# A change to a kernel

A Trainium2 kernel in raw Bass. Each change is traced through the code before it is run; then its result is given, and at the end why.

## The inputs

From the reference program:

~~~python
D_MODEL = 1024
BATCH = 1
SEQ = 256
DEPTH = 2
GRID_W = 64
CTX_LEN = 256
N_EVEN = (DEPTH + 1) // 2
N_ODD = DEPTH // 2
EPS = 1e-6
ROPE_HEAD_DIM = 64
ROPE_FREQS = ROPE_HEAD_DIM // 4
ROPE_BASE = 10000.0
SC_WIDTH = D_MODEL // 2
DA_HEADS = 4
DA_HEAD_DIM = ROPE_HEAD_DIM
DA_V_DIM = 2 * DA_HEAD_DIM
DA_QK_WIDTH = DA_HEADS * 2 * DA_HEAD_DIM
DA_WIDTH = DA_HEADS * DA_V_DIM
Q_BLOCK = 128
EVEN_SPLITS = (SC_WIDTH, 2 * SC_WIDTH, 3 * SC_WIDTH, 3 * SC_WIDTH + DA_QK_WIDTH, 3 * SC_WIDTH + 2 * DA_QK_WIDTH)
EVEN_IN = 3 * SC_WIDTH + 2 * DA_QK_WIDTH + DA_WIDTH
EVEN_OUT = SC_WIDTH + DA_WIDTH
POOL_WINDOWS = (2, 4, 8, 16)
POOL_RADII = tuple(w // 2 for w in POOL_WINDOWS)
POOL_GROUPS = 4
POOL_WIDTH = D_MODEL // 2
POOL_GROUP_DIM = POOL_WIDTH // POOL_GROUPS
RET_HEADS = 4
RET_QK_DIM = ROPE_HEAD_DIM
RET_V_DIM = 2 * RET_QK_DIM
RET_QK_WIDTH = RET_HEADS * RET_QK_DIM
RET_WIDTH = RET_HEADS * RET_V_DIM
RET_CHUNK = 128
ODD_OUT = POOL_WIDTH + RET_WIDTH
TOP_K = 4
def setup_inputs(seed=0):
    out = dict(first_inputs(seed))
    for name, value in second_inputs(seed + 1).items():
        if name != "x":
            out[name + "_2"] = value
    return out
def setup_inputs(seed=0):
    import zlib
    import numpy as np
    out = dict(_drawn_inputs(seed))
    spreads = {}
    factors = {'da_q_norm': 5.52,
     'da_k_norm': 4.811,
     'da_lq1': 7.666,
     'da_lk1': 8.0,
     'da_lq2': 6.449,
     'da_lk2': 8.0,
     'da_subln_g': 2.728,
     'pool_scale': 3.641,
     'ret_gn_g': 6.269,
     'ffn_conv_b': 8.0,
     'g_post_mix_2': 2.937,
     'attn_norm_w_2': 2.945,
     'hgrn_lb_2': 3.703,
     'hgrn_norm_w_2': 6.402,
     'g_post_ffn_2': 4.393,
     'b_router_2': 4.231,
     'b_gu_2': 8.0,
     'b_down_2': 8.0}
    for name, (base, spread) in spreads.items():
        noise = np.random.default_rng([zlib.crc32(name.encode()), seed]).standard_normal(out[name].shape)
        drawn = base * np.exp(spread * noise) if base else spread * noise
        out[name] = __import__('jax').numpy.asarray(drawn.astype(out[name].dtype))
    for name, factor in factors.items():
        out[name] = (out[name] * factor).astype(out[name].dtype)
    return out
~~~

## The kernel

This version passes the check below. Parts that the changes do not touch are left out, as marked.

~~~python
from contextlib import ExitStack
import numpy as np
import concourse.bass as bass
from concourse import mybir
ALU = mybir.AluOpType
ACT = mybir.ActivationFunctionType
AX = mybir.AxisListType
F32 = mybir.dt.float32
I32 = mybir.dt.int32
P = 128
D = 1024
DC = D // P
S = 256
# ... lines 14 to 18 left out
NE = 32
CAP = 64
MAXB = S * 4 // CAP + NE
RING = 12
LIGHTS = 5
NARROW = 7
# ... lines 25 to 30 stand in the diff
       ("pscale", 4), ("decf", 4), ("decb", 4), ("gng", 1),
       ("fcw_0", 66), ("fcw_1", 66), ("fcb_0", 22), ("fcb_1", 22),
       ("gpm", 8), ("gqm", 8), ("anw", 4), ("hnw", 4), ("gpf", 8), ("gqf", 8),
       ("bgu", 512), ("bdn", 256)]
TAB = [("ones", 256), ("eps", 1), ("ident", 128), ("bd64", 128), ("rot", 128), ("cos", 256), ("sin", 256),
       ("tri", 128), ("hmask", 128), ("rbase", 256), ("iota", 2 * CAP), ("bidx", MAXB + 1),
       ("hreset", 256), ("fold4", NE), ("fold", 64)]
# ... lines 38 to 83 left out
def program(nc, xin, vec, tab, late, brouter, mod_w, ev_w_in, ev_w_out, od_w_in, od_w_out, pool_w,
            ffn_w_up, ffn_w_down, w_ada, w_in2, w_out2, w_router, w_gu, w_down, out):
    with ExitStack() as ctx:
        def sb(name, shape, dt=F32):
            return ctx.enter_context(nc.sbuf_tensor(name, shape, dt))
        def sem(name):
            return ctx.enter_context(nc.semaphore(name))
        wring = sb("wring", [P, RING, SLOT])
        xT = sb("xT", [P, DC, T2])
        hT = sb("hT", [P, DC, T2])
        big = sb("big", [P, 24, T2])
# ... lines 95 to 101 left out
        sm = sb("sm", [P, 128])
        brow = sb("brow", [1, NE])
        rows = sb("rows", [P, 2, 256])
        topi = sb("topi", [P, 8], mybir.dt.uint32)
# ... lines 106 to 109 left out
        ends = routes[:, 2 * (MAXB + 1) + NE:2 * (MAXB + 1) + 2 * NE]
        total = routes[0:1, 2 * (MAXB + 1) + 2 * NE:2 * (MAXB + 1) + 2 * NE + 1]
        bank = [ctx.enter_context(nc.psum_tensor(f"bank{i}", [P, 512], F32)) for i in range(8)]
# ... lines 113 to 117 left out
        def C(name, a=0, b=None):
            at, n = TOFF[name]
            return tabs[:, at + a:at + (n if b is None else b)]
        ident, ones, bd64, rotm = C("ident"), C("ones", 0, P), C("bd64"), C("rot")
# ... lines 122 to 134 left out
        bank_full = [sem(f"bank_full{i}") for i in range(8)]
        bank_free = [sem(f"bank_free{i}") for i in range(8)]
        w_full = [sem(f"w_full{i}") for i in range(RING)]
        w_used = sem("w_used")
        names = {}
        def G(name):
            if name not in names:
                names[name] = sem(name)
            return names[name]
        turn = {}
        turns = [0] * 8
# ... lines 146 to 156 left out
        def full(eng, key):
            b, n = turn[key]
            eng.wait_ge(bank_full[b], n + 1)
            return bank[b]
        def freed(eng, key):
            b, n = turn[key]
            eng.wait_ge(bank_free[b], n + 1)
        def release(ins, key):
            ins.then_inc(bank_free[turn[key][0]], 1)
# ... lines 166 to 211 left out
        def DECAY(h):
            return sm[:, 64 + 8 * h:72 + 8 * h]
        H2 = big[:, 0:4, :].rearrange("p a b -> p (a b)").rearrange("p (t d) -> p t d", t=2)
        XS = big[:, 4, :]
        XG = big[:, 5, :]
        XN = big[:, 20, :]
        IDS = big[:, 14, 2 * NE + 4:2 * NE + 6]
        PACE = big[0:1, 14, 2 * NE + 6:2 * NE + 7]
        ITOK = rows.rearrange("p a b -> p (a b)")[:, 512 - CAP:512].bitcast(I32)
        GL = big[:, 6, :]
# ... lines 222 to 227 left out
        SEL = big[:, 12, S:S + 2 * CAP].rearrange("p (t s) -> p t s", t=2)
        SGS = big[:, 23, 0:4 * CAP].rearrange("p (t s) -> p t s", t=2)
        OH = big[:, 23, 4 * CAP:6 * CAP].rearrange("p (l s) -> p l s", l=2)
        BG = tmp[:, 1, :]
        BD = tmp[:, 2, 0:S]
        GT = tmp[:, 4, 0:S]
# ... lines 234 to 241 stand in the diff
        routed = big[0:NE, 15, 0:ROUTE]
        extra, light, blocks, past, lights, key, scratch, before, fewer = [
            big[:, 14, P + NE * i:P + NE * i + NE] for i in range(9)]
        span = big[0:NE, 15, ROUTE:ROUTE + MAXB + 1]
        own = [big[0:NE, 15, 300 + i:301 + i] for i in range(7)]
        ratio = [big[:, 15, 310 + i:311 + i] for i in range(3)]
        LP = GL[:, 0:S]
        pgain = sm[:, 112:120]
# ... lines 250 to 257 left out
        for i in range(NPAIR + 1):
            for name in (("first", "t4", "t2", "t1", "b21", "t3") if i == 0 else
                         ("first", "b22", "t2", "t1", "b21", "t3", "t4")):
# ... lines 261 to 279 left out
        MOE = {}
# ... lines 281 to 285 left out
        def _(pe):
            pending = [0]
            def mm(o, l, r, start, stop, inc=None):
                ins = pe.matmul(o, l, r, start=start, stop=stop, skip_group_check=True)
                if inc is not None:
                    ins.then_inc(inc, 1)
                elif pending[0]:
                    ins.then_inc(w_used, 1)
                    pending[0] -= 1
                return ins
            def claim(key, b=None):
                if b is None:
                    b = ringbank[0] % 4
                    ringbank[0] += 1
                turn[key] = (b, turns[b])
                if turns[b]:
                    pe.wait_ge(bank_free[b], turns[b])
                turns[b] += 1
                return bank[b], bank_full[b]
# ... lines 305 to 309 left out
            def done():
                pending[0] += 1
            def stat(key, mat, srcs, waits):
# ... lines 313 to 345 left out
            def modulation(m, part):
                w = (mod_w[0], mod_w[1], w_ada[0])[m].rearrange("(p t) n -> p t n", t=8)
                bk, fl = claim(("mr", m, part), 7)
                for s in range(4):
                    ws = slot((w[:, 2 * s:2 * s + 2, D * part:D * part + D], 2048)).rearrange("p (k n) -> p k n", k=2)
                    for k in range(2):
                        t = 2 * s + k
                        for g in range(4):
                            mm(bk[32 * g:32 * g + 32, 0:256], cs[:, t, :], ws[:, k, 256 * g:256 * g + 256],
                               t == 0, t == 7, fl if t == 7 and g == 3 else None)
                    done()
# ... lines 357 to 369 left out
            def turn_rows(m, part):
                freed(pe, ("mr", m, part))
                bk, fl = claim(("mod", m, part), 6 if m == 0 or (m == 1 and part % 2 == 0) else 7)
                for i in range(2):
                    ins = pe.transpose(bk[:, P * i:P * i + P], rows[:, part % 2, P * i:P * i + P], ident)
                ins.then_inc(fl, 1)
            def project(keys, src, n, T, wait=True, first=0, tok0=0):
# ... lines 377 to 414 left out
            def ffn_seven(l, T):
                n, half = 1 + 2 * l, T // 2
                norm(n)
                own = {}
# ... lines 419 to 435 left out
                for i in range(NPAIR):
                    x0, x1, y0, y1 = pair_banks(i, half)
                    if i < 2:
                        for b in range(4 * i, 4 * i + 4):
                            if turns[b]:
                                pe.wait_ge(bank_free[b], turns[b])
# ... lines 442 to 587 left out
            for h in range(4):
                stat(("os", h), ones, [hT[:, h, :]], lambda i: pe.wait_ge(G("o_squared"), h + 1))
# ... lines 590 to 603 left out
            for i in range(4):
                key = ("rk", i) if i < 2 else ("rq", i - 2)
# ... lines 606 to 757 left out
            for h in range(4):
                stat(("or2", h), ones, [hT[:, 4 + h, 0:S]], lambda i: freed(pe, ("or", h)))
            contract("wo2", w_out2[0], CAT2, S, lambda k: pe.wait_ge(G("cat2"), k + 1))
            stat("post", ones, [hT[:, c, 0:S] for c in range(DC)], lambda c: freed(pe, ("wo2", c)))
            modulation(2, 5)
            pe.wait_ge(G("late_params"), 32)
            bk, fl = claim("bg")
            for i in range(4):
                for q in range(4):
                    ins = mm(bk[NE * q:NE * q + NE, P * i:P * i + P], V("bgu")[:, 4 * q + i::16], ident, i == 0, i == 3)
            ins.then_inc(fl, 1)
            bk, fl = claim("bd")
            for i in range(2):
# ... lines 771 to 778 stand in the diff
                hwait(5, k)
# ... lines 780 to 788 stand in the diff
                    for i in range(4):
# ... lines 790 to 806 stand in the diff
                place()
            def wslot(s, e):
# ... lines 809 to 820 stand in the diff
            def gather(sels, inc):
                pe.wait_ge(G("m_sel"), sels)
                for tt in range(2):
                    for i in range(2):
                        last = tt == 1 and i == 1
                        xmm(halves(bank[7], i), SEL[:, tt, :], H2[:, tt, T2 * i:T2 * i + T2], tt == 0, tt == 1,
                            G("m_rows") if last else inc if (tt == 0 and i == 0) else None)
            def flip(dst, src, n, inc):
                for c in range(n):
                    ins = pe.transpose(dst[:, P * c:P * c + P], src[:, P * c:P * c + P], ident)
                ins.then_inc(inc, 1)
            def turn_act(hf):
                for c in (2 * hf, 2 * hf + 1):
                    at = 256 * (c // 2) + c % 2
                    ins = pe.transpose(bank[6 + c // 2][:, P * c:P * c + P], AV[:, at:at + 255:2], ident)
                    if c % 2:
                        ins.then_inc(G("m_at"), 1)
            def token_ids(sels, inc):
                pe.wait_ge(G("m_sel"), sels)
# ... lines 840 to 849 stand in the diff
                    for q in range(4):
                        inc = None
                        if t == 7 and q % 2:
                            inc = G("m_glu") if q == 1 else G("m_lin")
                        elif t < 7 and q == 3:
                            inc = G("moe_used")
                        elif t == 0 and q == 0:
                            inc = first
                        xmm(halves(bank[4 + q // 2], q % 2), kchunk(XG, t), ws[:, T2 * q:T2 * q + T2], False, t == 7, inc)
            def down(e, n, ss=range(4)):
                for s in ss:
# ... lines 861 to 863 left out
                    for j in range(2):
                        k = 2 * s + j
                        for i in range(2):
                            last = j == 1 and i == 1
                            xmm(halves(bank[6], i), kchunk(AC, k), ws[:, j, T2 * i:T2 * i + T2], k == 0, k == 7,
                                (G("m_y") if s == 3 else G("moe_used")) if last else None)
            def scatter(inc=None, halfway=None):
                for c4 in range(4):
                    if c4 == 2 and halfway:
                        halfway()
                    for i in range(2):
# ... lines 875 to 897 stand in the diff
                for r in range(4):
                    ins = mm(bk[NE * r:NE * r + NE, P * tt:P * tt + P], gate[:, tt, :], ident, tt == 0, tt == 1)
            ins.then_inc(fl, 1)
            pe.wait_ge(G("tables"), 1)
            nblk = pe.value_load(total, min_val=NE, max_val=MAXB - 1)
            gather(2, G("moe_used"))
            freed(pe, "bd")
            freed(pe, "gt")
            accs = [claim(("acc", r), r)[0] for r in range(4)]
            for i in range(2):
                for r in range(4):
                    of = slice(NE * r, NE * r + NE)
                    xmm(accs[r][:, S * i:S * i + S], BD[of, P * i:P * i + P], GT[of, :], i == 0, True)
# ... lines 911 to 913 left out
            flip(bank[7], XS, 4, G("m_x"))
            pe.wait_ge(G("m_xg"), 2)
            turn_act(1)
            pe.wait_ge(G("m_lin_in"), 1)
            pe.wait_ge(G("m_oh"), 2)
# ... lines 919 to 922 left out
            with pe.Fori(1, nblk) as b:
                e = pe.value_load(itab[0:1, 1, bass.ds(b, 1)], min_val=0, max_val=NE - 1)
                pe.wait_ge(G("m_xg"), b + 1)
                gate_up(range(2), e, G("moe_used"))
                pe.wait_ge(G("m_gs"), b)
                flip(bank[7], SGS.rearrange("p t s -> p (t s)"), 2, G("m_gt"))
                gate_up(range(2, 8), e)
                pe.wait_ge(G("m_sgt"), b)
                token_ids(b + 3, G("moe_used"))
                def banks_read():
                    pe.wait_ge(G("m_oh"), b + 2)
# ... lines 934 to 936 left out
                bias()
# ... lines 938 to 942 left out
            pe.wait_ge(G("m_xg"), nblk + 1)
            pe.wait_ge(G("m_gs"), nblk)
            flip(bank[7], SGS.rearrange("p t s -> p (t s)"), 2, G("m_gt"))
            pe.wait_ge(G("m_sgt"), nblk)
# ... lines 947 to 955 stand in the diff
        @block.scalar
        def _(act):
            chain = [0]
            def link(ins):
                chain[0] += 1
                ins.then_inc(G("act_chain"), 1)
                act.wait_ge(G("act_chain"), chain[0])
            def A(o, i, f, **kw):
                return act.activation(o, i, f, **kw)
            def rstd(key, o, n, width):
                bk = full(act, key)
                r = A(o, bk[:, 0:width], ACT.Ln, scale=1.0 / n, bias=C("eps"))
                release(r, key)
                freed(act, key)
                return A(o, o, ACT.Exp, scale=-0.5)
            def logs():
                act.preload_act_table_set("natural_log_exp_and_others")
            def norm_root(n, ready):
                m, part, T = NORM[n]
                if n in (0, 2, 4):
                    logs()
                for c in range(DC):
                    ready(c)
                    A(hT[:, c, 0:T], xT[:, c, 0:T], ACT.Square).then_inc(G("x_squared"), 1)
# ... lines 980 to 996 left out
            def ffn_seven(l, T):
                half = T // 2
                for i in range(NPAIR + 1):
                    if i < NPAIR:
                        act.wait_ge(G(f"st_prod{l}"), PRODUCTS[i, "first"])
                        if i >= 2:
                            act.wait_ge(G(f"st_c22{l}"), i - 1)
                        A(PART[i % 2][0][:, 0:half], pair_banks(i, half)[0], ACT.Copy).then_inc(G(f"st_p1{l}"), 1)
                    jj = (i - 1) // 2
                    if i % 2:
                        act.wait_ge(G(f"st_out{l}"), i)
                        act.wait_ge(G(f"st_c11{l}"), i)
                        for c in range(2):
# ... lines 1010 to 1012 left out
                            A(tmp[:, j % 4, 0:T], COUT[0][:, c, 0:T], ACT.Identity, scale=V1(f"fcw_{l}", FC + j),
                              bias=V1(f"fcb_{l}", j)).then_inc(G(f"ffn_mid{l}"), 1)
                    if i < NPAIR:
# ... lines 1016 to 1021 left out
                        A(COUT[i % 2][:, 0, 0:half], pair_banks(i, half)[0], ACT.Copy).then_inc(G(f"st_c11{l}"), 1)
# ... lines 1023 to 1046 left out
            act.dma_start(brow[:, :], brouter).then_inc(G("router_in"), 16)
# ... lines 1048 to 1071 left out
            def exps(u):
# ... lines 1073 to 1077 left out
                for m in range(2):
                    bk = full(act, ("s", u, m))
                    release(A(tmp[:, 2 * (u % 2) + m, 0:w], bk[:, 0:w], ACT.Exp, scale=0.125,
                              bias=sm[:, 8 + 8 * (u % 2) + m:9 + 8 * (u % 2) + m],
# ... lines 1082 to 1120 left out
            act.dma_start(xT[:, 2:DC, S:T2], late.rearrange("p (k s) -> p k s", s=S)).then_inc(G("late_loaded"), 16)
            link(A(sm[:, 24:32], vecs[:, VOFF["decf"][0]:VOFF["decf"][0] + 8], ACT.Exp))
            link(A(sm[:, 24:32], sm[:, 24:32], ACT.Copy, scale=-1.0))
            def decay(h):
# ... lines 1125 to 1129 left out
                A(EXPB, DISTB, ACT.Exp, scale=sm[:, 28 + h:29 + h]).then_inc(G("decays"), 1)
# ... lines 1131 to 1164 left out
            A(sm[:, 32:36], sm[:, 32:36], ACT.Sigmoid).then_inc(G("lb"), 1)
# ... lines 1166 to 1184 left out
            for h in range(4):
# ... lines 1186 to 1189 left out
                A(CAT2[4 + h], CAT2[4 + h], ACT.Exp, scale=-1.0).then_inc(G("exp_b"), 1)
# ... lines 1191 to 1195 left out
            def a_exp(u):
# ... lines 1197 to 1200 left out
                for i in range(len(hs)):
                    ins = A(tmp[:, u % 4, w * i:w * i + w], tmp[:, u % 4, w * i:w * i + w], ACT.Exp,
                            bias=st[:, i:i + 1], accum_out=st[:, 4 + i:5 + i])
# ... lines 1204 to 1260 left out
            for c in range(DC):
                bk = full(act, ("wo2", c))
                A(Y2[c], bk[:, 0:S], ACT.Copy, scale=pgain[:, c:c + 1])
# ... lines 1264 to 1266 left out
            bk = full(act, "bg")
            release(A(BG, bk[:, :], ACT.Copy), "bg")
            bk = full(act, "bd")
            release(A(BD, bk[:, 0:S], ACT.Copy), "bd")
            norm(5, lambda c: act.wait_ge(G("x_mixed"), c + 1))
            bk = full(act, "lp")
            release(A(LP, bk[:, 0:S], ACT.Copy), "lp")
            def take_h2(tt):
                for g in range(2):
# ... lines 1276 to 1285 stand in the diff
            def take_columns(n):
                act.wait_ge(G("m_xn"), n - 2)
                act.wait_ge(G("m_lin"), n - 1)
                A(XG, XN, ACT.Copy).then_inc(G("m_xg"), 1)
# ... lines 1290 to 1292 left out
            def take_act(n):
                for hf in range(2):
                    act.wait_ge(G("m_at"), 2 * n + hf - 1)
                    A(AC[:, S * hf:S * hf + S], bank[6 + hf][:, S * hf:S * hf + S], ACT.Copy).then_inc(G("m_ac"), 1)
            def take_g(n):
# ... lines 1298 to 1303 stand in the diff
            nblk = act.value_load(total, min_val=NE, max_val=MAXB - 1)
            sig(1)
            take_rows_x(2)
            take_act(1)
            with act.Fori(1, nblk) as b:
                take_g(b)
# ... lines 1310 to 1323 stand in the diff
            v = dve
            def link(ins):
                chain[0] += 1
                ins.then_inc(G("dve_chain"), 1)
                dve.wait_ge(G("dve_chain"), chain[0])
            def TT(o, a, b, op):
                return v.tensor_tensor(o, a, b, op)
            def TS(o, a, s1, s2, op0, op1=None):
                return v.tensor_scalar(o, a, s1, s2, op0, op1) if op1 is not None else v.tensor_scalar(o, a, s1, None, op0)
            def STT(o, a, s1, b, op0, op1):
                return v.scalar_tensor_tensor(o, a, s1, b, op0, op1)
            MUL, ADD, SUB = ALU.mult, ALU.add, ALU.subtract
            def modulation(m, part):
                w = 2 if m < 2 else 1
                key = ("mod", m, part)
                bk = full(dve, key)
                mv = modv[:, m, 8 * part:8 * part + 8, :].rearrange("p (g i) w -> p g i w", i=2)
                bs = V(f"mod_b{m}", 8 * part, 8 * part + 8).rearrange("p (g i) -> p g i", i=2)
                tr = bk[:, 0:256].rearrange("p (i g w) -> p g i w", i=2, g=4)
                for x in range(w):
                    ins = TT(mv[:, :, :, x], tr[:, :, :, 2 if m == 2 else x], bs, ADD)
                release(ins, key)
                if part % 3 == 1:
                    freed(dve, key)
                    gain = (("n1_0", "n2_0"), ("n1_1", "n2_1"), ("gpm", "gpf"))[m][part // 3]
                    STT(gsc[:, 2 * m + part // 3, :, 0:w], modv[:, m, 8 * part:8 * part + 8, 0:w], 1.0,
                        V(gain).unsqueeze(2).to_broadcast([P, DC, w]), ADD, MUL).then_inc(G("gsc"), 1)
            def norm(n):
                T = NORM[n][2]
                dve.wait_ge(G("rstd"), n + 1)
                for c in range(DC):
                    TT(hT[:, c, 0:T], xT[:, c, 0:T], tmp[:, 0, 0:T], MUL).then_inc(G("x_scaled"), 1)
# ... lines 1356 to 1501 left out
            TT(sm[0:64, 1:2], V("lq2")[0:64], V("lk2")[0:64], MUL).then_inc(G("lam_prod"), 1)
            TT(sm[:, 32:36], V("hlb", 0, 4), V("hlb", 4, 8), SUB).then_inc(G("lb_diff"), 1)
# ... lines 1504 to 1510 left out
            TS(sm[:, 4:5], sm[:, 2:3], sm[:, 3:4], LAM0, SUB, ADD).then_inc(G("lam"), 1)
# ... lines 1512 to 1529 left out
            def att_max(u):
# ... lines 1531 to 1537 left out
                TS(sm[:, o:o + 2], sm[:, o + 6:o + 8], -0.125, None, MUL).then_inc(G("att_max"), 1)
            def att_p(u):
# ... lines 1540 to 1547 left out
                STT(e0, e0, sm[:, o + 4:o + 5], e1, MUL, SUB).then_inc(G("att_p"), 1)
# ... lines 1549 to 1619 left out
                link(v.tensor_tensor_scan(cs_, C("ones"), RCAT[g], 0.0, MUL, ADD))
# ... lines 1621 to 1649 left out
            TS(sm[:, 36:40], sm[:, 32:36], -1.0, 1.0, MUL, ADD).then_inc(G("lb_rest"), 1)
            norm(4)
            dve.wait_ge(G("lb_rest"), 1)
            for h in range(4):
                freed(dve, ("frg", h))
                TS(KD[h], KE[h], sm[:, 36 + h:37 + h], sm[:, 32 + h:33 + h], MUL, ADD).then_inc(G("forget"), 1)
# ... lines 1656 to 1666 left out
            def gates(h):
# ... lines 1668 to 1672 left out
                TS(sm[:, 120:121], sm[:, 32:33], 1.0, None, MUL).then_inc(G("g_ready"), 1)
# ... lines 1674 to 1686 left out
            def a_p(u):
# ... lines 1688 to 1693 left out
                TT(t, t, st[:, 0:n].unsqueeze(2).to_broadcast([P, n, w]), MUL).then_inc(G("a_p"), 1)
            def hgrn_states(h):
# ... lines 1696 to 1714 left out
                TS(sm[:, 121:122], sm[:, 32:33], 1.0, None, MUL).then_inc(G("states"), 1)
# ... lines 1716 to 1737 left out
            for c in range(4):
                dve.wait_ge(G("as_rstd"), c + 1)
                STT(CAT2[c], OA[c], V1("anw", c), tmp[:, 4 + c // 2, S * (c % 2):S * (c % 2) + S], MUL,
                    MUL).then_inc(G("cat2"), 1)
            for h in range(4):
                dve.wait_ge(G("or_rstd"), h + 1)
                link(STT(OR[h], OR[h], V1("hnw", h), tmp[:, h // 2, S * (h % 2):S * (h % 2) + S], MUL, MUL))
                freed(dve, ("grg", h))
                TT(CAT2[4 + h], OR[h], GR[h], MUL).then_inc(G("cat2"), 1)
            dve.wait_ge(G("post_rstd"), 1)
# ... lines 1748 to 1773 stand in the diff
                freed(dve, ("rank", tt))
                link(TS(posn[:, tt, :], posn[:, tt, :], -1000.0, None, ADD))
# ... lines 1776 to 1789 stand in the diff
                ins = STT(extra, bk[:, 0:NE], float(CAP * i), extra, ALU.is_gt, ADD)
                if i == 2:
                    link(ins)
            release(ins, "count")
            freed(dve, "count")
            TS(light, extra, 0.0, None, ALU.is_equal)
            v.tensor_tensor_scan(past, C("ones", 0, NE), extra, 0.0, MUL, ADD)
            link(TS(blocks, extra, 1.0, None, ADD))
            link(v.tensor_tensor_scan(lights, C("ones", 0, NE), light, 0.0, MUL, ADD))
            TS(ratio[0], past[:, NE - 1:NE], 1.0, None, ALU.max)
            link(TS(ratio[1], lights[:, NE - 1:NE], 1.0, None, ALU.max))
            link(TS(ratio[2], ratio[0], float(LIGHTS), ratio[1], MUL, ALU.min))
# ... lines 1802 to 1808 stand in the diff
            link(v.tensor_tensor_reduce(out=scratch[mine, :], in0=blocks[mine, :], in1=C("ident", 0, NE)[mine, :],
                                        scale=1.0, scalar=0.0, op0=MUL, op1=ADD, accum_out=blocks_own))
            STT(before[mine, :], key[mine, :], key_own, blocks[mine, :], ALU.is_lt, MUL)
            link(TS(fewer[mine, :], key[mine, :], key_own, None, ALU.is_lt))
            v.tensor_reduce(start_own, before[mine, :], AX.X, ADD)
            link(v.tensor_reduce(place_own, fewer[mine, :], AX.X, ADD))
            TS(total, past[0:1, NE - 1:NE], float(NE), None, ADD)
            TS(last_own, start_own, blocks_own, -1.0, ADD, ADD)
            TT(end_own, start_own, blocks_own, ADD)
            bidx = C("bidx")[mine, :]
            link(TS(span, bidx, start_own, None, ALU.is_ge))
            link(STT(span, bidx, end_own, span, ALU.is_ge, ALU.subtract))
            M1 = MAXB + 1
            TS(routed[:, 0:M1], span, minus_p[mine, :], None, MUL)
            TS(routed[:, M1:2 * M1], span, place_own, -1.0, MUL, MUL)
            TS(routed[:, 2 * M1:2 * M1 + NE], place_of[mine, :], place_own, p_own, ALU.is_equal, MUL)
# ... lines 1825 to 1832 stand in the diff
            freed(dve, "tab")
            TS(sm[:, 124:125], sm[:, 32:33], 1.0, None, MUL).then_inc(G("tables"), 1)
            for tt in range(2):
                dve.wait_ge(G("gate_exp"), tt + 1)
                link(v.tensor_tensor_reduce(out=gate[:, tt, :], in0=rt[:, 32 * tt:32 * tt + 32], in1=msk[:, tt, :],
                                            scale=1.0, scalar=0.0, op0=MUL, op1=ADD,
                                            accum_out=sm[:, 106 + tt:107 + tt]))
                link(v.reciprocal(sm[:, 108 + tt:109 + tt], sm[:, 106 + tt:107 + tt]))
                link(TS(gate[:, tt, :], gate[:, tt, :], sm[:, 108 + tt:109 + tt], None, MUL))
            TS(sm[:, 125:126], sm[:, 32:33], 1.0, None, MUL).then_inc(G("gates"), 1)
            def select(e, b):
                for tt in range(2):
                    ins = TS(SEL[:, tt, :], C("iota", 0, CAP), offt[:, bass.ds(b, 1)], posn[:, tt, bass.ds(e, 1)], ADD,
                             ALU.is_equal)
                ins.then_inc(G("m_sel"), 1)
            def one_hot(e):
                one = C("fold").rearrange("p (l e) -> p l e", l=2)[:, :, bass.ds(e, 1)]
                v.tensor_copy(OH, one.to_broadcast([P, 2, CAP])).then_inc(G("m_oh"), 1)
            def gselect(e, b, n):
                for tt in range(2):
                    ins = TS(SGS[:, tt, :], C("iota"), offt[:, bass.ds(b, 1)], posn[:, tt, bass.ds(e, 1)], ADD,
# ... lines 1854 to 1859 left out
            def take_x(n):
                dve.wait_ge(G("m_x"), n)
                v.tensor_copy(XG, bank[7][:, :]).then_inc(G("m_xg"), 1)
            def activate(n, e):
                dve.wait_ge(G("m_glu"), n)
                TS(GL, bank[4][:, :], 7.0, None, ALU.min).then_inc(G("m_glu_in"), 1)
                one_hot(e)
                dve.wait_ge(G("m_lin"), n)
                TS(LI, bank[5][:, :], 7.0, -7.0, ALU.min, ALU.max).then_inc(G("m_lin_in"), 1)
                dve.wait_ge(G("m_glu_in"), n)
                dve.wait_ge(G("m_lin_in"), n)
                STT(LI, LI, 1.0, GL, ADD, MUL).then_inc(G("m_prod"), 1)
# ... lines 1872 to 1874 left out
            def take_ids(n, held):
# ... lines 1876 to 1878 left out
                v.tensor_copy(ITOK[0:1, :], bank[7][0:1, 0:CAP]).then_inc(G("m_tok"), 1)
            def take_y(n):
                dve.wait_ge(G("m_y"), n)
                v.tensor_copy(YK, bank[6][:, :]).then_inc(G("m_yk"), 1)
            dve.wait_ge(G("tables"), 1)
            nblk = dve.value_load(total, min_val=NE, max_val=MAXB - 1)
            e1 = dve.value_load(itab[0:1, 0, 1:2], min_val=0, max_val=NE - 1)
            select(e1, 1)
            activate(1, e1)
            e2 = dve.value_load(itab[0:1, 0, 2:3], min_val=0, max_val=NE - 1)
# ... lines 1889 to 1892 left out
            with dve.Fori(1, nblk) as b:
                ep = dve.value_load(itab[0:1, 0, bass.ds(b - 1, 1)], min_val=0, max_val=NE - 1)
                en = dve.value_load(itab[0:1, 0, bass.ds(b + 1, 1)], min_val=0, max_val=NE - 1)
                es = dve.value_load(itab[0:1, 0, bass.ds(b + 2, 1)], min_val=0, max_val=NE - 1)
# ... lines 1897 to 1900 left out
                activate(b + 1, en)
                take_ids(b + 2, b)
            fgain = sm[:, 112:120]
            TT(fgain, V("gqf"), modv[:, 2, 40:48, 0], MUL)
# ... lines 1905 to 1918 stand in the diff
                    TT(xT[:, c, 0:S], xT[:, c, 0:S], YF[c], ADD).then_inc(G("x_last"), 1)
        @block.gpsimd
        def _(pool):
            def sum_squares(n):
# ... lines 1923 to 1929 left out
            def norm_affine(n):
                m, part, T = NORM[n]
                pool.wait_ge(G("gsc"), n + 1)
                for c in (1, 5):
                    pool.wait_ge(G("x_scaled"), DC * n + c + 1)
                    for hf in range(T // S):
                        ins = pool.tensor_scalar(hT[:, c, S * hf:S * hf + S], hT[:, c, S * hf:S * hf + S],
                                                 gsc[:, n, c, hf:hf + 1], modv[:, m, 8 * part + c, hf:hf + 1],
# ... lines 1938 to 1946 left out
            nblk = pool.value_load(total, min_val=NE, max_val=MAXB - 1)
            with pool.Fori(1, nblk) as b:
                pool.wait_ge(G("m_tok"), b)
                pool.wait_ge(G("m_xg"), b + 1)
                pool.tensor_tensor(PACE, IDS[0:1, 0:1], IDS[0:1, 1:2], ALU.add)
                for g in range(CAP // 16):
                    _, toks = nc.values_load_multi_w_load_instructions(
                        ITOK[0:1, 16 * g:16 * g + 16], engines=[pool.engine], min_val=0, max_val=S - 1,
                        skip_runtime_bounds_check_because="each is 0 or the number of one token, below S")
                    for i, t in enumerate(toks):
# ... lines 1957 to 1963 stand in the diff
        def _(sp):
            sp.dma_start(xT[:, :, :], xin).then_inc(G("x_loaded"), 16)
            n0 = MOE["slot0"]
            def load(n, src, w):
                i = places[n][0]
                sp.dma_start(wring[:, i, 0:w] if len(src.shape) == 2 else
                             wring[:, i, 0:w].rearrange("p (k n) -> p k n", k=src.shape[1]),
                             src).then_inc(w_full[i], 16)
            def wait_free(n):
                i, uses, last = places[n]
                if last >= 0:
                    sp.wait_ge(w_used, min(last + 1, n))
                if last == PAIR_SLOT["back", 0]:
                    for part in range(5):
                        full(sp, ("mr", 1, part))
                if last == PAIR_SLOT["back", 1]:
                    full(sp, ("mr", 2, 1))
                    full(sp, ("mr", 2, 2))
            def load_mod(n):
                m, part = SUMMED[n // 8]
                t = n % 8
                if n == 0:
                    sp.wait_ge(w_used, PAIR_SLOT["free"])
                if n == 8:
                    sp.wait_ge(G("st_prod0"), PRODUCTS[NPAIR - 1, "b22"])
                    sp.wait_ge(G("st_out0"), NPAIR)
                if n == 48:
                    sp.wait_ge(G("st_prod1"), PRODUCTS[NPAIR - 1, "b22"])
                    sp.wait_ge(G("st_out1"), NPAIR)
                if n >= 3:
                    sp.wait_ge(G("mod_acc"), summed[n - 2])
                w = (mod_w[0], mod_w[1], w_ada[0])[m].rearrange("(p t) n -> p t n", t=8)
                sp.dma_start(mod_tile(n), w[:, t, D * part:D * part + D]).then_inc(G(f"modw_in{n % 3}"), 16)
# ... lines 1997 to 2000 left out
            for n, (src, w) in enumerate(stream):
                wait_free(n)
                load(n, src, w)
                for k in beside.get(n, ()):
                    load_mod(k)
            def expert(s, e):
                if s < GUC:
                    return w_gu[0, e, P * s:P * s + P, :]
                return w_down[0, e, 256 * (s - GUC):256 * (s - GUC) + 256, :].rearrange("(p j) n -> p j n", p=P)
            for s in range(RING):
# ... lines 2011 to 2017 stand in the diff
                    sp.wait_ge(G("moe_used"), done * RING + (s + 1))
                    src = (w_gu[0, bass.ds(e, 1), P * s:P * s + P, :].rearrange("a p n -> p (a n)") if s < GUC else
# ... lines 2020 to 2027 stand in the diff
    return np.asarray(a).reshape(-1, P).T
def kernel(**inputs):
    import concourse.bacc as _bacc
    from concourse.bass_utils import run_bass_kernel_spmd as _run
# ... lines 2032 to 2068 left out
~~~

## The check

Each version is built for the chip and then run in the instruction-level simulator with its race detector on. The run must end, and the outputs must be finite and agree with the reference within bounds. A version can fail by a data race, a semaphore race, a deadlock, NaN or inf, wrong values, a read of memory that it has not written, or a refusal by the build. The simulator fills memory that was never written with NaN and refuses most reads of bytes that still belong to an earlier tile.

## Change 1, to the kernel above

~~~diff
--- before.py
+++ after.py
@@ -25,6 +25,7 @@
 SLOT = 2048
 GUC = 8
 HC = 32
+NEVER = -3.0e38
 VEC = [("cin", 16), ("c2", 8), ("mod_b0", 48), ("n1_0", 8), ("n2_0", 8), ("scw", 12), ("qg", 1), ("kg", 1),
        ("lq1", 1), ("lk1", 1), ("lq2", 1), ("lk2", 1), ("subln", 1), ("hlb", 8),
        ("mod_b1", 48), ("mod_b2", 48), ("n1_1", 8), ("n2_1", 8),
@@ -234,8 +235,8 @@
         posn = big[:, 13, 0:64].rearrange("p (t e) -> p t e", t=2)
         gate = big[:, 13, 64:128].rearrange("p (t e) -> p t e", t=2)
         offt = big[:, 13, 128:128 + MAXB + 1]
-        lg = big[:, 13, 192:256].rearrange("p (t e) -> p t e", t=2)
-        lr = big[:, 13, 256:320].rearrange("p (t e) -> p t e", t=2)
+        lg = big[:, 13, 192:264].rearrange("p (t e) -> p t e", t=2)
+        left = big[:, 15, 320:392].rearrange("p (t e) -> p t e", t=2)
         msk = big[:, 13, 320:384].rearrange("p (t e) -> p t e", t=2)
         rt = big[:, 13, 416:512]
         ROUTE = 3 * (MAXB + 1) + 2 * NE
@@ -771,8 +772,27 @@
                 for r in range(4):
                     ins = mm(bk[NE * r:NE * r + NE, P * i:P * i + P], V("bdn")[:, 2 * r + i::8], ident, i == 0, i == 1)
             ins.then_inc(fl, 1)
+            def xmm(o, l, r, start, stop, inc=None):
+                ins = pe.matmul(o, l, r, start=start, stop=stop, skip_group_check=True)
+                if inc is not None:
+                    ins.then_inc(inc, 1)
+            def halves(bk, i):
+                return bk[CAP * i:CAP * i + CAP, :]
+            def bias():
+                for hf, i in ((0, 0), (1, 1), (0, 1), (1, 0)):
+                    rows_of = slice(64 * hf, 64 * hf + 64)
+                    xmm(halves(bank[4 + hf], i), OH[rows_of, i, :], BG[rows_of, :], True, False)
+            turn_rows(2, 5)
             norm(5)
+            for b in (4, 5):
+                pe.wait_ge(bank_free[b], turns[b])
+            freed(pe, "bg")
+            pe.wait_ge(G("m_oh"), 1)
+            bias()
             pe.wait_ge(G("router_in"), 32)
+            for tt in range(2):
+                bk, _ = claim(("lg", tt))
+                mm(bk[:, 0:NE], ones[0:1, :], brow[0:1, :], True, False)
             bk, fl = claim("lp")
             for k in range(DC):
                 s = k % 4
@@ -780,9 +800,8 @@
                 mm(bk[NE * s:NE * s + NE, 0:S], wr[:, k, :], hT[:, k, 0:S], k < 4, k >= 4, fl if k == DC - 1 else None)
             freed(pe, "lp")
             for tt in range(2):
-                bk, fl = claim(("lg", tt))
-                mm(bk[:, 0:NE], LP[:, P * tt:P * tt + P], C("fold4"), True, False)
-                mm(bk[:, 0:NE], ones[0:1, :], brow[0:1, :], False, True, fl)
+                b = turn["lg", tt][0]
+                mm(bank[b][:, 0:NE], LP[:, P * tt:P * tt + P], C("fold4"), False, True, bank_full[b])
             def turn_h2(tt):
                 for g in range(2):
                     bk, fl = claim(("h2", tt, g), 6 + g)
@@ -790,17 +809,16 @@
                         ins = pe.transpose(bk[:, P * i:P * i + P], hT[:, 4 * g + i, P * tt:P * tt + P], ident)
                     ins.then_inc(fl, 1)
             turn_h2(0)
-            turn_rows(2, 5)
-            pe.wait_ge(G("mask"), 2)
             for tt in range(2):
+                pe.wait_ge(G("mask"), tt + 1)
                 bk, fl = claim(("rank", tt))
                 mm(bk[:, 0:NE], C("tri"), msk[:, tt, :], True, tt == 0, fl if tt == 0 else None)
                 if tt:
                     mm(bk[:, 0:NE], ones, msk[:, 0, :], False, True, fl)
+            turn_h2(1)
             bk, fl = claim("count")
             for tt in range(2):
                 mm(bk[:, 0:NE], ones, msk[:, tt, :], tt == 0, tt == 1, fl if tt else None)
-            turn_h2(1)
             base = len(stream)
             MOE["slot0"] = base
             for s in range(RING):
@@ -809,12 +827,6 @@
                 i, uses, last = places[base + s]
                 pe.wait_ge(w_full[i], e * 16 + 16 * (uses + 1))
                 return wring[:, i, :]
-            def xmm(o, l, r, start, stop, inc=None):
-                ins = pe.matmul(o, l, r, start=start, stop=stop, skip_group_check=True)
-                if inc is not None:
-                    ins.then_inc(inc, 1)
-            def halves(bk, i):
-                return bk[CAP * i:CAP * i + CAP, :]
             def kchunk(x, k):
                 at = P * (k % 4) + CAP * (k // 4)
                 return x[:, at:at + CAP]
@@ -840,10 +852,6 @@
                 for tt in range(2):
                     xmm(bank[7][0:1, 0:CAP], IDS[:, tt:tt + 1], SEL[:, tt, :], tt == 0, tt == 1,
                         G("m_rows") if tt else inc)
-            def bias():
-                for hf, i in ((0, 0), (1, 1), (0, 1), (1, 0)):
-                    rows_of = slice(64 * hf, 64 * hf + 64)
-                    xmm(halves(bank[4 + hf], i), OH[rows_of, i, :], BG[rows_of, :], True, False)
             def gate_up(ts, e, first=None):
                 for t in ts:
                     ws = wslot(t, e)
@@ -875,23 +883,19 @@
                         c = 4 * i + c4
                         xmm(bank[c // 2][:, S * (c % 2):S * (c % 2) + S],
                             YK[CAP * i:CAP * i + CAP, P * c4:P * c4 + P], SGT[CAP * i:CAP * i + CAP, :],
-                            False, False, inc if c == 7 else None)
-            for b in range(4, 8):
-                pe.wait_ge(bank_free[b], turns[b])
+                            False, False, inc)
             for g in range(2):
                 freed(pe, ("h2", 0, g))
                 freed(pe, ("h2", 1, g))
             gather(1, None)
             pe.wait_ge(G("m_rows_out"), 1)
             flip(bank[7], XS, 4, G("m_x"))
+            pe.wait_ge(G("m_xg"), 1)
+            gate_up(range(1), 0)
             pe.wait_ge(G("routed"), 1)
             bk, fl = claim("tab")
             mm(bk[:, 0:ROUTE], ones[0:NE, :], routed, True, True, fl)
-            freed(pe, "bg")
-            pe.wait_ge(G("m_oh"), 1)
-            bias()
-            pe.wait_ge(G("m_xg"), 1)
-            gate_up(range(8), 0)
+            gate_up(range(1, 8), 0)
             pe.wait_ge(G("gates"), 1)
             bk, fl = claim("gt")
             for tt in range(2):
@@ -947,9 +951,9 @@
             pe.wait_ge(G("m_yk"), nblk)
             scatter(G("moe_done"))
             pe.wait_ge(G("m_lin_in"), nblk)
-            for n, c in enumerate((0, 1, 2, 3, 6, 7, 4, 5)):
+            for n, c in enumerate((0, 1, 4, 5, 2, 3, 6, 7)):
                 if c < 6:
-                    pe.wait_ge(G("fin_sq_act"), c + 1)
+                    pe.wait_ge(G("fin_sq_act"), n + 1)
                 else:
                     pe.wait_ge(G("fin_sq_dve"), 1)
                 mm(bank[4][:, 0:S], ones, hT[:, c, 0:S], n == 0, n == DC - 1, G("fin_stat") if n == DC - 1 else None)
@@ -1276,10 +1280,10 @@
                     bk = full(act, ("h2", tt, g))
                     release(A(H2[:, tt, T2 * g:T2 * g + T2], bk[:, :], ACT.Copy), ("h2", tt, g))
             take_h2(0)
+            take_h2(1)
             for tt in range(2):
                 act.wait_ge(G("neg_top"), tt + 1)
-                A(rt[:, 32 * tt:32 * tt + 32], lg[:, tt, :], ACT.Exp, bias=sm[:, 104 + tt:105 + tt]).then_inc(G("gate_exp"), 1)
-            take_h2(1)
+                A(rt[:, 32 * tt:32 * tt + 32], lg[:, tt, 0:NE], ACT.Exp, bias=sm[:, 104 + tt:105 + tt]).then_inc(G("gate_exp"), 1)
             def take_rows_x(n):
                 act.wait_ge(G("m_rows"), n)
                 A(XS, bank[7][:, :], ACT.Copy).then_inc(G("m_rows_out"), 1)
@@ -1298,6 +1302,8 @@
                 act.wait_ge(G("m_gt"), n)
                 A(SGT, bank[7][:, 0:S], ACT.Copy).then_inc(G("m_sgt"), 1)
             take_rows_x(1)
+            act.wait_ge(G("m_x"), 1)
+            A(XG, bank[7][:, :], ACT.Copy).then_inc(G("m_xg"), 1)
             bk = full(act, "gt")
             release(A(GT, bk[:, 0:S], ACT.Copy), "gt")
             act.wait_ge(G("tables"), 1)
@@ -1310,14 +1316,17 @@
                 sig(b + 1)
                 take_columns(b + 2)
                 take_act(b + 1)
+            logs()
             take_g(nblk)
-            logs()
-            act.wait_ge(G("moe_done"), 1)
-            for c in range(6):
+            for c, ready in ((0, 4), (1, 4), (4, 4), (5, 4), (2, 8), (3, 8)):
+                act.wait_ge(G("moe_done"), ready)
                 A(hT[:, c, 0:S], bank[c // 2][:, S * (c % 2):S * (c % 2) + S], ACT.Square).then_inc(G("fin_sq_act"), 1)
             act.wait_ge(G("fin_stat"), 1)
             link(A(tmp[:, 0, 0:S], bank[4][:, 0:S], ACT.Ln, scale=1.0 / D, bias=C("eps")))
             A(tmp[:, 0, 0:S], tmp[:, 0, 0:S], ACT.Exp, scale=-0.5).then_inc(G("fin_rstd"), 1)
+            for c in range(5, DC):
+                act.wait_ge(G("x_last"), c - 4)
+                act.dma_start(out[P * c:P * c + P, :], xT[:, c, 0:S]).then_inc(G("stored"), 16)
         @block.vector
         def _(dve):
             chain = [0]
@@ -1748,26 +1757,29 @@
             for c in range(DC):
                 link(TT(Y2[c], Y2[c], tmp[:, 0, 0:S], MUL))
                 TT(xT[:, c, 0:S], xT[:, c, 0:S], Y2[c], ADD).then_inc(G("x_mixed"), 1)
+            v.tensor_copy(OH, C("fold").rearrange("p (l e) -> p l e", l=2)[:, :, 0:1].to_broadcast([P, 2, CAP])
+                          ).then_inc(G("m_oh"), 1)
+            minus_p = C("rbase", 0, 1)
+            key_own, blocks_own, start_own, place_own, end_own, last_own, p_own = own
+            for tt in range(2):
+                TS(IDS[:, tt:tt + 1], minus_p, -1.0, float(P * tt), MUL, ADD)
+            TS(p_own, minus_p[0:NE, :], -1.0, None, MUL)
+            for tt in range(2):
+                v.memset(lg[:, tt, NE:NE + 4], NEVER)
+            modulation(2, 5)
             norm(5)
             top = sm[:, 40:56]
-            idxf = sm[:, 56:64]
             for tt in range(2):
                 bk = full(dve, ("lg", tt))
-                release(v.tensor_copy(lg[:, tt, :], bk[:, 0:NE]), ("lg", tt))
+                release(v.tensor_copy(lg[:, tt, 0:NE], bk[:, 0:NE]), ("lg", tt))
                 freed(dve, ("lg", tt))
-                link(v.max(top[:, 8 * tt:8 * tt + 8], lg[:, tt, :]))
-                v.max_index(topi[:, 0:8], top[:, 8 * tt:8 * tt + 8], lg[:, tt, :])
-                link(TS(sm[:, 104 + tt:105 + tt], top[:, 8 * tt:8 * tt + 1], -1.0, None, MUL))
-                link(v.tensor_copy(idxf, topi[:, 0:8]))
-                link(TS(msk[:, tt, :], C("iota", 0, NE), idxf[:, 0:1], None, ALU.is_equal))
-                for i in range(1, 4):
-                    ins = STT(msk[:, tt, :], C("iota", 0, NE), idxf[:, i:i + 1], msk[:, tt, :], ALU.is_equal, ADD)
-                    if i < 3:
-                        link(ins)
-                ins.then_inc(G("mask"), 1)
-                dve.wait_ge(G("mask"), tt + 1)
-                TS(sm[:, 122:123], sm[:, 32:33], 1.0, None, MUL).then_inc(G("neg_top"), 1)
-            modulation(2, 5)
+                first = top[:, 8 * tt:8 * tt + 8]
+                link(v.max(first, lg[:, tt, 0:NE]))
+                link(v.memset(first[:, 4:8], NEVER))
+                link(v.match_replace(left[:, tt, :], first, lg[:, tt, :], -NEVER))
+                TT(msk[:, tt, :], left[:, tt, 0:NE], lg[:, tt, 0:NE], ALU.not_equal).then_inc(G("mask"), 1)
+                TS(sm[:, 104 + tt:105 + tt], first[:, 0:1], -1.0, None, MUL).then_inc(G("neg_top"), 1)
+            dve.wait_ge(G("mask"), 2)
             for tt in range(2):
                 bk = full(dve, ("rank", tt))
                 release(STT(posn[:, tt, :], bk[:, 0:NE], 1000.0, msk[:, tt, :], ADD, MUL), ("rank", tt))
@@ -1776,14 +1788,7 @@
             for tt in range(2):
                 ins = TS(SEL[:, tt, :], C("iota", 0, CAP), posn[:, tt, 0:1], None, ALU.is_equal)
             ins.then_inc(G("m_sel"), 1)
-            v.tensor_copy(OH, C("fold").rearrange("p (l e) -> p l e", l=2)[:, :, 0:1].to_broadcast([P, 2, CAP])
-                          ).then_inc(G("m_oh"), 1)
-            minus_p = C("rbase", 0, 1)
             place_of = C("iota", 0, NE)
-            key_own, blocks_own, start_own, place_own, end_own, last_own, p_own = own
-            for tt in range(2):
-                TS(IDS[:, tt:tt + 1], minus_p, -1.0, float(P * tt), MUL, ADD)
-            TS(p_own, minus_p[0:NE, :], -1.0, None, MUL)
             bk = full(dve, "count")
             link(TS(extra, bk[:, 0:NE], float(CAP), None, ALU.is_gt))
             for i in range(2, 4):
@@ -1802,7 +1807,8 @@
             TS(scratch, lights, -0.5, ratio[0], ADD, MUL)
             link(TS(key, past, ratio[2], 0.25, MUL, ADD))
             link(v.copy_predicated(key, light.bitcast(I32), scratch))
-            link(v.memset(key[:, 0:1], -1.0))
+            link(v.memset(key[:, 0:1], -2.0))
+            link(v.memset(key[:, 1:2], -1.0))
             mine = slice(0, NE)
             link(v.tensor_tensor_reduce(out=scratch[mine, :], in0=key[mine, :], in1=C("ident", 0, NE)[mine, :], scale=1.0,
                                         scalar=0.0, op0=MUL, op1=ADD, accum_out=key_own))
@@ -1825,8 +1831,6 @@
             TS(routed[:, 2 * M1 + NE:2 * M1 + 2 * NE], place_of[mine, :], place_own, last_own, ALU.is_equal, MUL)
             link(STT(routed[:, 2 * M1 + 2 * NE:ROUTE], bidx, start_own, span, ALU.subtract, MUL))
             TS(sm[:, 126:127], sm[:, 32:33], 1.0, None, MUL).then_inc(G("routed"), 1)
-            dve.wait_ge(G("m_x"), 1)
-            v.tensor_copy(XG, bank[7][:, :]).then_inc(G("m_xg"), 1)
             bk = full(dve, "tab")
             v.tensor_copy(routes[:, 0:ROUTE - MAXB - 1], bk[:, 0:ROUTE - MAXB - 1])
             release(TS(offt, bk[:, ROUTE - MAXB - 1:ROUTE], -float(CAP), None, MUL), "tab")
@@ -1905,14 +1909,14 @@
             el = dve.value_load(itab[0:1, 0, bass.ds(nblk - 1, 1)], min_val=0, max_val=NE - 1)
             gselect(el, nblk - 1, nblk)
             take_y(nblk)
-            dve.wait_ge(G("moe_done"), 1)
+            dve.wait_ge(G("moe_done"), 8)
             link(v.tensor_copy(big[:, 19, :], bank[3][:, :]))
             y = big[:, 19, :].rearrange("p (c s) -> p c s", s=S)
             TT(hT[:, 6:8, 0:S], y, y, MUL).then_inc(G("fin_sq_dve"), 1)
             dve.wait_ge(G("fin_rstd"), 1)
             for c in range(DC):
                 ins = STT(YF[c], bank[c // 2][:, S * (c % 2):S * (c % 2) + S], fgain[:, c:c + 1], tmp[:, 0, 0:S], MUL, MUL)
-                if c < DC - 1:
+                if c < 5:
                     ins.then_inc(G("y_final"), 1)
                 else:
                     link(ins)
@@ -1957,7 +1961,7 @@
                         s = 16 * g + i
                         ins = pool.tensor_copy(target[:, :, :, s:s + 1], source[:, :, :, bass.ds(t, 1)])
                 ins.then_inc(G("m_xn"), 1)
-            for c in range(DC - 1):
+            for c in range(5):
                 pool.wait_ge(G("y_final"), c + 1)
                 pool.tensor_tensor(xT[:, c, 0:S], xT[:, c, 0:S], YF[c], ALU.add).then_inc(G("x_final"), 1)
         @block.sync
@@ -2011,7 +2015,11 @@
                 wait_free(n0 + s)
                 load(n0 + s, expert(s, 0), SLOT)
             sp.wait_ge(G("tables"), 1)
-            with sp.Fori(1, NE) as turn:
+            done = sp.value_load(ends[0:1, 0:1], min_val=0, max_val=MAXB - 2)
+            for s in range(RING):
+                sp.wait_ge(G("moe_used"), done * RING + (s + 1))
+                load(n0 + s, expert(s, 1), SLOT)
+            with sp.Fori(2, NE) as turn:
                 done = sp.value_load(ends[0:1, bass.ds(turn - 1, 1)], min_val=0, max_val=MAXB - 2)
                 e = sp.value_load(turn_of[0:1, bass.ds(turn, 1)], min_val=0, max_val=NE - 1)
                 for s in range(RING):
@@ -2020,8 +2028,8 @@
                            w_down[0, bass.ds(e, 1), 256 * (s - GUC):256 * (s - GUC) + 256, :].rearrange(
                                "a (p j) n -> p j (a n)", p=P))
                     load(n0 + s, src, SLOT)
-            for c in range(DC):
-                sp.wait_ge(G("x_final") if c < DC - 1 else G("x_last"), c + 1 if c < DC - 1 else 1)
+            for c in range(5):
+                sp.wait_ge(G("x_final"), c + 1)
                 sp.dma_start(out[P * c:P * c + P, :], xT[:, c, 0:S]).then_inc(G("stored"), 16)
             sp.wait_ge(G("stored"), 16 * DC)
 def columns(a):
~~~

### Trace

1. Hunks in order.
- Constant `NEVER`; `lg` widens to `big[:,13,192:264]` (2 x 36). `lr` goes and `left` is `big[:,15,320:392]`.
- PE: `xmm`, `halves`, `bias` defined earlier. `turn_rows(2, 5)` goes before `norm(5)`; `bias()` on banks 4 and 5 comes after it.
- PE: `lg` claimed before `lp`, with the bias-row matmul first and the fold matmul closing.
- PE: rank waits per mask; `turn_h2(1)` between rank and count.
- PE: `scatter` increments on every matmul; the wait over banks 4..7 is removed; first `gate_up` split 1 + 7.
- PE: final statistic order becomes 0,1,4,5,2,3,6,7.
- ACT: `take_h2(1)` before the exponentials; first XG copy; `logs()` earlier; squares after `moe_done` 4 or 8; stores of chunks 5..7.
- DVE: OH, IDS, `p_own`, pads and `modulation(2, 5)` early; mask by `match_replace`; key[1] = -1; final split at 5.
- Pool and SP: five chunks; SP loads expert 1 without reading `turn_of`.

2. Space in `big`. MAXB = 1024/64 + 32 = 48, ROUTE = 3·49 + 64 = 211. Row 15 holds `routed` 0:211, `span` 211:260, `own` 300:307, `ratio` 310:313, then `left` 320:392. In row 13 `offt` ends at 177, `lg` is 192:264 and `msk` starts at 320. The visible names do not overlap.

3. Does the mask select exactly four experts? `v.max(first, lg[:, tt, 0:NE])` gives eight values, and `v.memset(first[:,4:8], NEVER)` leaves four. `match_replace` changes those four to 3.0e38 and may use the NEVER values on pad columns 32..35. `not_equal` reads only columns 0:NE, so it yields four ones whatever happens in the pads. Each dependent step is linked: max, memset and match_replace. The pad memsets are unlinked, but later linked instructions on the strict-FIFO engine complete first. +-3.0e38 is finite in fp32. Nothing NaN is read.

4. Mask consumers. `mask` rises to 1 and 2. PE rank 0 waits for 1; rank 1 reads both masks after 2. DVE waits for 2 before using `msk` in `posn`. `neg_top` follows `lg`'s copy, whose release DVE awaited through `freed`, so ACT's exp has ordered inputs. `topi` and `idxf` lose their only printed uses.

5. Early `turn_rows(2, 5)`: can it deadlock? It needs ("mr",2,5) released. PE issues that modulation before "bg". ACT's sequence from "bg" on is printed and has no row evacuation, and DVE's after `post_rstd` has none either, so the release sits in the omitted ACT lines before "bg". ACT does not need norm 5 to get there. `claim(("mod", 2, 5), 7)` is consumed by DVE's `modulation(2, 5)`, after x_mixed. PE norm 5 needs x_mixed, which DVE produces first. No cycle.

6. Early bias. It writes banks 4 and 5 with start True after `bank_free[b] >= turns[b]`. `freed(pe, "bg")` proves BG written, `m_oh` 1 proves OH written. Later ring claims use banks 0..3, and h2 uses 6 and 7, so nothing printed writes 4 or 5 before `gate_up`. The next `one_hot` follows `m_glu` 1, hence follows the bias reads. The removed waits for 6 and 7 are covered by `freed(("h2",1,g))`, the final claims there.

7. `lg` accumulation. Call bg's bank r: bd r+1, norm statistic r+2 if it takes one ring bank, lg0 r+3, lg1 r, lp r+1, rank0 r+2, rank1 r+3, count r, tab r+1. Each claim waits for its predecessor. Between the opening and closing matmul of an lg bank no other claim takes it. The first sets the bits over all 128 partitions and 32 columns and the second adds. Only the second increments `bank_full`. `brow` is guarded by `router_in` 32. Rank 1 waits for DVE's release of lg0, which precedes the masks.

8. `take_h2(1)` order. ACT waits for PE's `turn_h2(1)`, which waits for mask 2 and for bank 6/7 release by `take_h2(0)`. DVE reaches mask 2 without ACT's exponentials. No cycle.

9. First XG copy on ACT. PE flips into bank 7 and signals `m_x` 1; ACT copies and raises `m_xg` to 1; PE waits for 1 before `gate_up` and before `gather(2)` overwrites bank 7. The later increment to 2 follows PE's next flip, which follows that wait. The change of incrementing engine is ordered. ACT needs nothing beyond its own `m_rows_out`, already signalled.

10. `moe_used` count. Block 0: gate_up 7 (1 + 6 after the split), gather 1, down 3, next block's first 1 = 12. Loop: 1 + 2 + 5 + token_ids 1 + down 3 = 12. The loop's scatter call is left out, but the 12 leaves no room for an increment from it, so it passes no `moe_used`. RING still matches.

11. Forced expert 1. Keys are -2, -1, then positive: `past·ratio + 0.25` or `(lights - 0.5)·ratio` with lights at least 1. Places 0 and 1 are experts 0 and 1. SP loads expert 1 after `ends[0]·12 + s + 1`, the old condition for turn 1; the loop then starts at 2. `w_full` rises once per turn as before.

12. Scatter and squares. c4 = 0..3 issues 0,4,1,5,2,6,3,7. At `moe_done` 4 banks 0 and 2 are finished; at 8 all are. ACT squares 0,1,4,5 then 2,3, matching PE's `n + 1` waits. DVE waits for 8. One new overlap: ACT writes `hT[:,0]`, 1, 4, 5 while PE still reads YK and SGT. Their definitions are left out, so no fault can be set down. `logs()` before `take_g` leaves a Copy, which the Trainium skill's ScalarE page lists in every table set.

13. Output. DVE raises `y_final` for 0..4 and `x_last` to 1,2,3 for 5,6,7. ACT waits `c - 4` = 1,2,3; Pool and SP cover 0..4. SP's only wait on `stored` is the full 128 = 16·8, so DMAs on two queues sharing it cannot satisfy it early, in line with the skill's DMA page.

14. Writes moved ahead of the router matmuls: OH in row 23, IDS in row 14, `p_own` in row 15 and pads in row 13. PE's wo2 reads are over by `post_rstd`. BG is in `tmp`, `LP` in row 6. Where `wr` lives is left out; no printed line puts it under those columns.

15. Weighing. Every printed count and order closes. The riskiest new access is the early bias in banks 4 and 5, closed by the `bank_free` waits with `freed(pe, "bg")` and `m_oh` 1. The remaining doubt is placement of omitted buffers. The forecast is a pass.

Verdict before the run: it passes the check (chance of passing: 77 in 100).

### Result

The version passed the check. It also gave the right result on a Trainium2 chip.

## Why change 1 passed

A near version failed with a data race:

~~~text
PsumBankConflict: PSUM bank conflict (core 0): Activation READ(bank0) and the earlier PE WRITE(bank0) both use PSUM bank 0, partitions 0-31, and nothing orders them: the earlier instruction is PE instruction #5702 and engine Activation is only synchronized with PE instructions through #5700.
Prior Instruction I-4667 :  PE Matmult out=[dt.float32@bank0_set+256:[[512, 128], [1, 256]]] in=[dt.float32@big_set+6144:[[12288, 64], [1, 256]], dt.float32@big_set+5760:[[12288, 64], [1, 128]]] start_tensor_calc=False stop_tensor_calc=False tile_size=(64, 128) tile_position=(0, 0)  update:S[moe_done]++1
[cut]
~~~

From that version to this one:

~~~diff
--- before.py
+++ after.py
@@ -952,5 +952,5 @@
             scatter(G("moe_done"))
             pe.wait_ge(G("m_lin_in"), nblk)
-            for n, c in enumerate((0, 4, 1, 5, 2, 3, 6, 7)):
+            for n, c in enumerate((0, 1, 4, 5, 2, 3, 6, 7)):
                 if c < 6:
                     pe.wait_ge(G("fin_sq_act"), n + 1)
@@ -1319,5 +1319,5 @@
             logs()
             take_g(nblk)
-            for c, ready in ((0, 1), (4, 2), (1, 3), (5, 4), (2, 5), (3, 7)):
+            for c, ready in ((0, 4), (1, 4), (4, 4), (5, 4), (2, 8), (3, 8)):
                 act.wait_ge(G("moe_done"), ready)
                 A(hT[:, c, 0:S], bank[c // 2][:, S * (c % 2):S * (c % 2) + S], ACT.Square).then_inc(G("fin_sq_act"), 1)
~~~

The easiest place to break is the start of the final squares while `scatter` still accumulates. Each PSUM bank holds two chunks, c and c+1. `scatter` issues chunks 0, 4, 1, 5, 2, 6, 3, 7 and raises `moe_done` once per matmul. Banks 0 and 2 are therefore finished only at counts 3 and 4, and banks 1 and 3 at 7 and 8.

The passing loop waits for 4 before reading banks 0 and 2, and for 8 before reading bank 1. DVE waits for 8 before reading bank 3. The four matmuls still outstanding at count 4 write only banks 1 and 3.

The near version let ACT square chunk 0 at `moe_done` 1. The message names exactly that read of bank 0 against the PE write at `bank0_set+256`, which is chunk 1, the third scatter matmul: #5702, with ACT synchronized through #5700. Disjoint columns do not help. By the message and the Trainium skill's PSUM page, two engines may not touch one bank and quadrant together.

The second changed hunk sets the ACT order to 0, 1, 4, 5, 2, 3. The first gives PE the same order, so `n + 1` still names the right square.

The trace in hindsight. Step 12 decided it: it lists the scatter order and finds banks 0 and 2 finished at 4 and all of them at 8, which is the rule the near version broke. Step 15 ranks the early bias as the riskiest access instead, but closes it soundly. Steps 5, 12 and 14 rested on left-out lines: where ACT evacuates the rows, where YK and SGT live, and where `wr` lives. The simulator pass shows no race or wrong value from them in that run; the chip run separately gave the right result. Recounted, `moe_used` is 12 per expert block and `stored` ends at 128.

To carry over. When a reader's wait is split so that it starts before a series of PSUM matmuls ends, list the matmuls in issue order and check that the count covers the last write to the whole bank, not only to the chunk being read, or that the later writes to that bank wait for the reader.
